# Software-pipelined output stores on the ScalarE queue: each whole tile's store moves into the next tile's work, with a peeled first tile and shifted loop and tail

A Trainium2 kernel in Tile, reviewed for correctness before it was run.

## The reference

~~~python
import numpy as np
def setup_inputs():
    batch, seq, vocab = 16, 512, 50000
    return {
        "x": np.random.randn(batch, seq, vocab).astype(np.float32),
    }
def reference(x: np.ndarray) -> np.ndarray:
    max_x = np.max(x, axis=-1, keepdims=True)
    shifted = x - max_x
    log_sum_exp = np.log(np.sum(np.exp(shifted), axis=-1, keepdims=True))
    return (shifted - log_sum_exp).astype(np.float32)
import numpy as _np_drawn
_drawn = setup_inputs
def setup_inputs():
    _np_drawn.random.seed(99010983)
    return _drawn()
~~~

## The kernel before

This version passed the check below.

~~~python
from contextlib import ExitStack
import concourse.bass as bass
import concourse.tile as tile
from concourse import bass_utils, mybir
from concourse._compat import with_exitstack
FP32 = mybir.dt.float32
ACT = mybir.ActivationFunctionType
ALU = mybir.AluOpType
AX = mybir.AxisListType.X
P = 128
SQ = 32
G = 4
R = P // G
C = 3125
NBUF = 4
NS = 4
GS = G * NS
RS = P // GS
class Count:
    def __init__(self, sem):
        self.sem = sem
        self.seen = 0
    def next(self, ins, n=1):
        self.seen += n
        return ins.wait_op(self.sem, self.seen, "sem-ge")
    def settle(self, engine):
        if self.seen:
            engine.wait_ge(self.sem, self.seen).then_inc(self.sem, -self.seen)
        self.seen = 0
def take(engine, sem, n=16):
    engine.wait_ge(sem, n).then_inc(sem, -n)
def cols(c):
    return slice(c * C, (c + 1) * C)
@with_exitstack
def kernel_body(
    ctx: ExitStack,
    tc: tile.TileContext,
    x: bass.AP,
    out: bass.AP,
):
    nc = tc.nc
    xf = x.flatten_outer_dims()
    of = out.flatten_outer_dims()
    N, V = xf.shape
    W = V // G
    assert N % R == 0 and W == NS * C and V == GS * C
    ntiles = N // R
    rounds = (ntiles - NBUF) // NBUF
    assert ntiles % NBUF == 0 and rounds >= 2
    tail = range(1 + rounds * NBUF, ntiles - 1)
    xt = xf.rearrange("(t r) (g w) -> t (r g) w", r=R, g=G)
    ot = of.rearrange("(t r) (g w) -> t (r g) w", r=R, g=G)
    xs = xf.rearrange("(t s r) (g w) -> t s (r g) w", s=NS, r=RS, g=GS)
    os = of.rearrange("(t s r) (g w) -> t s (r g) w", s=NS, r=RS, g=GS)
    def run(a, first, n):
        part = a[first : first + NBUF * n].rearrange("(q i) p w -> q i p w", i=NBUF)
        return lambda q, i: part[bass.ds(q, 1), i].rearrange("o p w -> (o p) w")
    data = ctx.enter_context(tc.tile_pool(name="data", bufs=1))
    stats = ctx.enter_context(tc.tile_pool(name="stats", bufs=1))
    consts = ctx.enter_context(tc.tile_pool(name="consts", bufs=1))
    dump_pool = ctx.enter_context(
        tc.tile_pool(name="dump", bufs=1, space=bass.MemoryType.PSUM)
    )
    sum_pool = ctx.enter_context(
        tc.tile_pool(name="sums", bufs=1, space=bass.MemoryType.PSUM)
    )
    ones = {g: consts.tile([P, P], FP32, name=f"ones{g}") for g in (G, GS)}
    bufs = [data.tile([P, W], FP32, name=f"buf{j}") for j in range(NBUF)]
    dump = dump_pool.tile([P, C], FP32, name="dump")
    sums = sum_pool.tile([P, NBUF + NS], FP32, name="sums")
    rowsums = [sums[:, k : k + 1] for k in range(NBUF + NS)]
    def each(n, width, name):
        return [stats.tile([P, width], FP32, name=f"{name}{j}") for j in range(n)]
    negms, parts, scales, scaleds = (
        each(NBUF, NS, n) for n in ("negm", "part", "scale", "scaled")
    )
    negmaxs, logs = each(NBUF + NS, SQ, "negmax"), each(NBUF + NS, 1, "logsum")
    (sub_sum,) = each(1, NS, "sub_sum")
    (negp,) = each(1, 1, "negp")
    (allneg,) = each(1, SQ, "allneg")
    (rowneg,) = each(1, SQ // G, "rowneg")
    (spread,) = each(1, SQ, "spread")
    ctx.enter_context(tc.tile_critical())
    def sem(name):
        return ctx.enter_context(nc.semaphore(name))
    landed = [sem(f"landed{j}") for j in range(NBUF)]
    landed_part = [sem(f"landed_part{s}") for s in range(NS)]
    stored = [sem(f"stored{j}") for j in range(NBUF)]
    ready = sem("ones_ready")
    on_dve = Count(sem("on_dve"))
    on_act = Count(sem("on_act"))
    shifted = Count(sem("shifted"))
    agreed = Count(sem("agreed"))
    rescaled = Count(sem("rescaled"))
    summed = Count(sem("summed"))
    summed_part = Count(sem("summed_part"))
    added = Count(sem("added"))
    logged = Count(sem("logged"))
    subtracted = Count(sem("subtracted"))
    block = ctx.enter_context(nc.Block())
    @block.gpsimd
    def _(gpsimd):
        k = 0
        for g in (GS, G):
            view = ones[g].rearrange("p (r g) -> p r g", g=g)
            r = P // g
            gpsimd.memset(ones[g], 1.0).then_inc(ready)
            gpsimd.affine_select(
                out=view, in_=view, pattern=[[-g, r], [0, g]], base=0,
                channel_multiplier=1, compare_op=ALU.is_ge, fill=0.0,
            ).wait_op(ready, k + 1, "sem-ge").then_inc(ready)
            gpsimd.affine_select(
                out=view, in_=view, pattern=[[g, r], [0, g]], base=g - 1,
                channel_multiplier=-1, compare_op=ALU.is_ge, fill=0.0,
            ).wait_op(ready, k + 2, "sem-ge").then_inc(ready)
            k += 3
    @block.sync
    def _(sync):
        def load(j, src):
            sync.dma_start(out=bufs[j], in_=src).then_inc(landed[j], 16)
        def load_parts(j, t):
            for s in range(NS):
                sync.dma_start(out=bufs[j][:, cols(s)], in_=xs[t, s]).then_inc(
                    landed_part[s], 16
                )
        load_parts(0, 0)
        for t in range(1, NBUF):
            load(t, xt[t])
        take(sync, stored[0], 16 * NS)
        load(0, xt[NBUF])
        src = run(xt, NBUF + 1, rounds - 1)
        with sync.Fori(0, rounds - 1) as q:
            for i in range(NBUF):
                j = (i + 1) % NBUF
                take(sync, stored[j])
                load(j, src(q, i))
        for t in tail:
            take(sync, stored[t % NBUF])
            load(t % NBUF, xt[t])
        take(sync, stored[NBUF - 1])
        load_parts(NBUF - 1, ntiles - 1)
        for j in range(NBUF - 1):
            take(sync, stored[j])
        take(sync, stored[NBUF - 1], 16 * NS)
    @block.vector
    def _(vector):
        def share(k, g, op, negate):
            on_dve.next(
                vector.transpose(out=allneg, in_=negp.to_broadcast([P, SQ]))
            ).then_inc(on_dve.sem)
            on_dve.next(
                vector.tensor_reduce(
                    out=rowneg[:, : SQ // g],
                    in_=allneg.rearrange("p (r g) -> p r g", g=g),
                    op=op, axis=AX, negate=negate,
                )
            ).then_inc(on_dve.sem)
            on_dve.next(
                vector.tensor_copy(
                    out=spread.rearrange("p (r g) -> p r g", g=g),
                    in_=rowneg[:, : SQ // g, None].to_broadcast([P, SQ // g, g]),
                )
            ).then_inc(on_dve.sem)
            on_dve.next(
                vector.transpose(out=negmaxs[k], in_=spread)
            ).then_inc(agreed.sem)
        def subtract(k, buf):
            logged.next(
                vector.tensor_scalar(
                    out=buf, in0=buf, scalar1=negmaxs[k][:, 0:1], scalar2=logs[k],
                    op0=ALU.add, op1=ALU.subtract,
                )
            ).then_inc(subtracted.sem)
        def whole(j):
            take(vector, landed[j])
            for c in range(NS):
                vector.tensor_reduce(
                    out=negms[j][:, c : c + 1], in_=bufs[j][:, cols(c)],
                    op=ALU.max, axis=AX, negate=True,
                ).then_inc(shifted.sem if c < NS - 1 else on_dve.sem)
            on_dve.next(vector.nop()).then_inc(shifted.sem)
            vector.tensor_reduce(
                out=negp, in_=negms[j], op=ALU.min, axis=AX
            ).then_inc(on_dve.sem)
            share(j, G, ALU.min, False)
            rescaled.next(
                vector.tensor_mul(out=scaleds[j], in0=scales[j], in1=parts[j])
            ).then_inc(summed.sem)
            subtract(j, bufs[j])
        def in_parts(j):
            for s in range(NS):
                take(vector, landed_part[s])
                vector.reduce_max(
                    out=negp, in_=bufs[j][:, cols(s)], axis=AX
                ).then_inc(on_dve.sem)
                share(NBUF + s, GS, ALU.max, True)
                if s:
                    subtract(NBUF + s - 1, bufs[j][:, cols(s - 1)])
            subtract(NBUF + NS - 1, bufs[j][:, cols(NS - 1)])
        def settle():
            for count in (on_dve, rescaled, logged):
                count.settle(vector)
        in_parts(0)
        settle()
        with vector.Fori(0, rounds):
            for i in range(NBUF):
                whole((i + 1) % NBUF)
            settle()
        for t in tail:
            whole(t % NBUF)
        in_parts(NBUF - 1)
    @block.scalar
    def _(scalar):
        def log(k):
            added.next(
                scalar.activation(out=logs[k], in_=rowsums[k], func=ACT.Ln)
            ).then_inc(logged.sem)
        def store(j, dst, buf):
            subtracted.next(scalar.dma_start(out=dst, in_=buf)).then_inc(stored[j], 16)
        def whole(j, dst):
            for c in range(NS):
                shifted.next(
                    scalar.activation(
                        out=dump, in_=bufs[j][:, cols(c)], func=ACT.Exp,
                        bias=negms[j][:, c : c + 1], scale=1.0,
                        accum_out=parts[j][:, c : c + 1],
                    )
                ).then_inc(on_act.sem)
                on_act.next(scalar.nop())
            agreed.next(
                scalar.activation(
                    out=scales[j], in_=negms[j], func=ACT.Exp,
                    bias=negmaxs[j][:, 0:1], scale=-1.0,
                )
            ).then_inc(rescaled.sem)
            log(j)
            store(j, dst, bufs[j])
        def in_parts(j, t):
            for s in range(NS):
                agreed.next(
                    scalar.activation(
                        out=dump, in_=bufs[j][:, cols(s)], func=ACT.Exp,
                        bias=negmaxs[NBUF + s][:, 0:1], scale=1.0,
                        accum_out=sub_sum[:, s : s + 1],
                    )
                ).then_inc(summed_part.sem)
                if s:
                    store(j, os[t, s - 1], bufs[j][:, cols(s - 1)])
                log(NBUF + s)
            store(j, os[t, NS - 1], bufs[j][:, cols(NS - 1)])
        def settle():
            for count in (on_act, shifted, agreed, added, subtracted):
                count.settle(scalar)
        nc.scalar.preload_act_table_set("natural_log_exp_and_others")
        in_parts(0, 0)
        settle()
        dst = run(ot, 1, rounds)
        with scalar.Fori(0, rounds) as q:
            for i in range(NBUF):
                whole((i + 1) % NBUF, dst(q, i))
            settle()
        for t in tail:
            whole(t % NBUF, ot[t])
        in_parts(NBUF - 1, ntiles - 1)
    @block.tensor
    def _(tensor):
        def whole(j):
            for c in range(NS):
                ins = tensor.matmul(
                    rowsums[j], ones[G], scaleds[j][:, c : c + 1],
                    start=c == 0, stop=c == NS - 1,
                )
                if c == 0:
                    summed.next(ins)
            ins.then_inc(added.sem)
        def in_parts():
            for s in range(NS):
                summed_part.next(
                    tensor.matmul(
                        rowsums[NBUF + s], ones[GS], sub_sum[:, s : s + 1],
                        start=True, stop=True,
                    )
                ).then_inc(added.sem)
            summed_part.settle(tensor)
        tensor.wait_ge(ready, 6)
        in_parts()
        with tensor.Fori(0, rounds):
            for i in range(NBUF):
                whole((i + 1) % NBUF)
            summed.settle(tensor)
        for t in tail:
            whole(t % NBUF)
        in_parts()
_INS = ['x']
_OUTS = [((16, 512, 50000), 'float32')]
def kernel(**inputs):
    import numpy as _np
    import concourse.bacc as _bacc
    import concourse.tile as _tile
    from concourse import mybir as _mybir
    from concourse.bass_utils import run_bass_kernel_spmd as _run
    nc = _bacc.Bacc("TRN2", target_bir_lowering=False, num_devices=1)
    arrays, args = {}, []
    for name in _INS:
        a = _np.ascontiguousarray(inputs[name])
        if a.dtype.kind in "iu":
            a = a.astype(_np.int64)
        arrays[f"in_{name}_dram"] = a
        args.append(nc.dram_tensor(f"in_{name}_dram", a.shape, _mybir.dt.from_np(a.dtype), kind="ExternalInput").ap())
    for i, (shape, dtype) in enumerate(_OUTS):
        dt = _mybir.dt.from_np(_np.dtype(dtype))
        args.append(nc.dram_tensor(f"out_{i}_dram", shape, dt, kind="ExternalOutput").ap())
    with _tile.TileContext(nc) as tc:
        kernel_body(tc, *args)
    r = _run(nc, [arrays], core_ids=[0])
    got = tuple(r.results[0][f"out_{i}_dram"] for i in range(len(_OUTS)))
    return got[0]
~~~

## The change

The change takes the output store off the end of each tile on the ScalarE queue, where it held the next tile's exponentials behind VectorE's final subtraction. The store of tile t-1 is now issued inside `whole` for tile t, after `GATE` = 2 of its four exponential chunks, when the subtraction is expected to be finished. Tile 1 is peeled ahead of the loop without a store. The loop computes tiles 2 to 253 while storing 1 to 252, and the tail computes the last whole tile and drains the last two stores.

~~~diff
--- before.py
+++ after.py
@@ -13,8 +13,9 @@
 R = P // G
 C = 3125
 NBUF = 4
 NS = 4
+GATE = 2
 GS = G * NS
 RS = P // GS
 class Count:
     def __init__(self, sem):
@@ -216,10 +217,12 @@
                 scalar.activation(out=logs[k], in_=rowsums[k], func=ACT.Ln)
             ).then_inc(logged.sem)
         def store(j, dst, buf):
             subtracted.next(scalar.dma_start(out=dst, in_=buf)).then_inc(stored[j], 16)
-        def whole(j, dst):
+        def whole(j, dst=None):
             for c in range(NS):
+                if c == GATE and dst is not None:
+                    store((j - 1) % NBUF, dst, bufs[(j - 1) % NBUF])
                 shifted.next(
                     scalar.activation(
                         out=dump, in_=bufs[j][:, cols(c)], func=ACT.Exp,
                         bias=negms[j][:, c : c + 1], scale=1.0,
@@ -233,9 +236,8 @@
                     bias=negmaxs[j][:, 0:1], scale=-1.0,
                 )
             ).then_inc(rescaled.sem)
             log(j)
-            store(j, dst, bufs[j])
         def in_parts(j, t):
             for s in range(NS):
                 agreed.next(
                     scalar.activation(
@@ -253,15 +255,17 @@
                 count.settle(scalar)
         nc.scalar.preload_act_table_set("natural_log_exp_and_others")
         in_parts(0, 0)
         settle()
+        whole(1)
         dst = run(ot, 1, rounds)
         with scalar.Fori(0, rounds) as q:
             for i in range(NBUF):
-                whole((i + 1) % NBUF, dst(q, i))
+                whole((i + 2) % NBUF, dst(q, i))
             settle()
-        for t in tail:
-            whole(t % NBUF, ot[t])
+        for t in tail[1:]:
+            whole(t % NBUF, ot[t - 1])
+        store(t % NBUF, ot[t], bufs[t % NBUF])
         in_parts(NBUF - 1, ntiles - 1)
     @block.tensor
     def _(tensor):
         def whole(j):
~~~

## The check

The check is the build for the chip, then a run in the instruction-level simulator with its race detector on. The run must end, and the outputs must be finite and agree with the reference within bounds. The ways it can end:

A. it passes
B. a data race: two accesses to the same memory (SBUF, PSUM or DRAM) that nothing orders, a PSUM bank conflict among them
C. a semaphore race: a wait that different increments can meet, or an increment or clear that is not ordered with a wait and can change what the wait sees
D. deadlock or hang: instructions wait on each other for ever, whether the build finds the cycle, the simulator stops, or the run times out
E. NaN or inf turns up in an output or on the way
F. wrong values: finite, but they differ from the reference by more than the check allows
G. a read of memory that was never written or still holds another tile's data, or an access out of bounds
H. the build refuses the kernel: no space, an operand or instruction that the hardware rules do not allow, or a check of the builder such as low-precision accumulation
I. the chip stops the program with an error

## The review, before the run

Sizes: N = 8192, R = 32, `ntiles` = 256, `rounds` = 63, `tail` = 253, 254. Tile t lives in `bufs[t % 4]`.

**Tile and buffer indices.** In trip q, step i, `whole((i + 2) % NBUF, dst(q, i))` computes tile 2+4q+i. It stores `bufs[(i + 1) % 4]` to `ot[1+4q+i]`, which is the matching tile. The tail computes 254 while storing 253, and `store(t % NBUF, ot[t], bufs[t % NBUF])` then stores 254. All tiles are covered once. Safe.

**Buffer reuse.** The store waits on `subtracted`. Sync reloads a buffer only after `take(sync, stored[j])`, and VectorE touches it only after `take(vector, landed[j])`, or in `in_parts` after `take(vector, landed_part[s])`. Safe.

**Does the delayed store block itself?** At c == 2 of tile t it waits for the subtraction of t-1. VectorE issues that before any reduction of t, and chunk 0 of t has already waited for such a reduction. Safe.

**`dump`, `parts`, `scales`, `logs`, `sums`.** The exponentials are still chained by `on_act.next(scalar.nop())`. The multiply still waits on `rescaled`. A matmul of tile t+1 follows VectorE's multiply, which follows `subtract(t)`, which waited on `logged`, so Ln has already read `rowsums`. Safe.

**Unordered increments near `settle`.** The scalar settle of `subtracted` can now overlap VectorE's increment for the next tile. The earlier version already let `shifted` and `agreed` overlap in the same way. The subtraction removes only what was counted, so a surplus survives. Low risk.

**Counts against the loop.** This is the doubtful place. `Count.next` adds to a Python field, `self.seen += n`, and freezes that value into the instruction. The body of `scalar.Fori` is built once, so its wait values are the same on all 63 trips. They are right only if `seen` is 0 when the body is built, as it is after `settle()`.

The new order is `in_parts(0, 0)`, `settle()`, `whole(1)`, then the loop. No settle stands between `whole(1)` and `with scalar.Fori(0, rounds) as q:`. The peeled tile leaves `shifted.seen` = 4, `on_act.seen` = 4, `agreed.seen` = 1 and `added.seen` = 1. `subtracted.seen` is 0 because no store was issued.

The body is therefore built with `shifted` and `on_act` waits of 5 to 20, and `agreed` and `added` waits of 2 to 5. Its settle subtracts 20, 20, 5, 5, and 4 for `subtracted`.

Trip 0: the peeled tile's increments are still in the semaphores, so every wait means what it should. After tile 5 the settle takes `shifted` from 20 to 0, and likewise `on_act`, `agreed` and `added`.

Trip 1: the first instruction is the exponential of chunk 0 of tile 6, which waits for `shifted` >= 5. VectorE gives four increments for tile 6: three reductions and the `nop`. It shares the maximum, increments `agreed`, and stops at `rescaled.next(vector.tensor_mul(...))`. That needs the `scales` activation of tile 6, which is queued on ScalarE behind the blocked exponential.

`shifted` stays at 4 and the wait needs 5. VectorE waits for ScalarE and ScalarE waits for VectorE. TensorE waits on `summed`, and sync soon stops on `stored`.

Even if that wait passed, `on_act.next(scalar.nop())` would want 5 from a semaphore that ScalarE alone raises and that would hold 1. The balance also fails: each trip consumes 20 `shifted` increments, while four tiles supply 16.

A settle right after `whole(1)` would start the body at 1 and close this. Nothing in trip 0 appears to fail earlier.

**Numerics.** Formulas are unchanged.

Least trust: the counters entering the scalar loop.

A 2%, B 2%, C 4%, D 89%, E 0.5%, F 1%, G 0.5%, H 0.5%, I 0.5%.

Forecast: D

## The result

The version deadlocked.

~~~text
DeadlockException: Deadlock detected!
simulate(): machine quiescent with 44 timeline(s) still parked — deadlock:
  core 0 I-142: parked on SemWait { wait: SyncWait { sync_type: semaphore, id: 109, ant_name: Some("stored1"), wait_mode: sem_ge_imm, wait_value: Some(16), wait_reg: None }, receive_overhead_ns: 0 }
  core 0 I-226: parked on SemWait { wait: SyncWait { sync_type: semaphore, id: 117, ant_name: Some("rescaled"), wait_mode: sem_ge_imm, wait_value: Some(2), wait_reg: None }, receive_overhead_ns: 7 }
  core 0 I-227: parked on DeviceAcquire { device: Engine { engine: DVE, component: WAIT_STAGE }, role: OTHER, parts: DeviceParts { mask: 65535, mode: 0 } }
  core 0 I-228: parked on DeviceAcquire { device: Engine { engine: DVE, component: WAIT_STAGE }, role: OTHER, parts: DeviceParts { mask: 65535, mode: 0 } }
  core 0 I-346: parked on DeviceAcquire { device: Engine { engine: Activation, component: WAIT_STAGE }, role: OTHER, parts: DeviceParts { mask: 65535, mode: 0 } }
  core 0 I-346: parked on SemWait { wait: SyncWait { sync_type: semaphore, id: 115, ant_name: Some("shifted"), wait_mode: sem_ge_imm, wait_value: Some(5), wait_reg: None }, receive_overhead_ns: 8 }
  core 0 I-347: parked on DeviceAcquire { device: Engine { engine: Activation, component: WAIT_STAGE }, role: OTHER, parts: DeviceParts { mask: 65535, mode: 0 } }
  core 0 I-438: parked on DeviceAcquire { device: Engine { engine: PE, component: WAIT_STAGE }, role: OTHER, parts: DeviceParts { mask: 65535, mode: 0 } }
  core 0 I-438: parked on SemWait { wait: SyncWait { sync_type: semaphore, id: 118, ant_name: Some("summed"), wait_mode: sem_ge_imm, wait_value: Some(2), wait_reg: None }, receive_overhead_ns: 29 }
  core 0 I-439: parked on DeviceAcquire { device: Engine { engine: PE, component: WAIT_STAGE }, role: OTHER, parts: DeviceParts { mask: 65535, mode: 0 } }
  core 0 I-440: parked on DeviceAcquire { device: Engine { engine: PE, component: WAIT_STAGE }, role: OTHER, parts: DeviceParts { mask: 65535, mode: 0 } }
  core 0 I-441: parked on DeviceAcquire { device: Engine { engine: PE, component: WAIT_STAGE }, role: OTHER, parts: DeviceParts { mask: 65535, mode: 0 } }
  core 0 I-442: parked on DeviceAcquire { device: Engine { engine: PE, component: WAIT_STAGE }, role: OTHER, parts: DeviceParts { mask: 65535, mode: 0 } }
  core 0 I-443: parked on DeviceAcquire { device: Engine { engine: PE, component: WAIT_STAGE }, role: OTHER, parts: DeviceParts { mask: 65535, mode: 0 } }
[cut]
~~~

## The repair

A later version passed the same check. Against the failing version:

~~~diff
--- before.py
+++ after.py
@@ -257,6 +257,7 @@
         in_parts(0, 0)
         settle()
         whole(1)
+        settle()
         dst = run(ot, 1, rounds)
         with scalar.Fori(0, rounds) as q:
             for i in range(NBUF):
~~~

## Why

**The lines.** The change puts `whole(1)` between the scalar queue's `settle()` and `with scalar.Fori(0, rounds) as q:`. `Count.next` does `self.seen += n` while the program is being built and freezes `self.seen` into the wait. The loop body is built once, so each trip reuses the same wait values. They hold for every trip only if `seen` is 0 where the body starts.

**The counts.** The peeled tile makes four calls on `shifted`, four on `on_act`, one on `agreed` and one on `added`. The body therefore starts from 4, 4, 1 and 1. Its first exponential waits for `shifted` >= 5, which is the value in the tool's message. The settle at the end of the body subtracts 20, 20, 5 and 5, while four tiles supply 16, 16, 4 and 4.

**Trip 0 passes.** The peeled tile's increments are still in the semaphores, so tile 2's first reduction brings `shifted` to 5. Tiles 1 to 5 supply exactly 20, 20, 5 and 5, and the settle takes all of them off.

**Trip 1 stops.** ScalarE starts tile 6, again at `shifted` >= 5. VectorE raises `shifted` four times per tile, so it reaches 4. The code order is:

- On ScalarE, the blocked exponential of tile 6 stands before tile 6's `scales` activation, which carries `.then_inc(rescaled.sem)`.
- On VectorE, tile 6's `tensor_mul`, under `rescaled.next(`, stands before the reductions of tile 7. The first of those would be the fifth `shifted` increment.

ScalarE waits for a reduction that VectorE holds behind its multiply. VectorE waits for an activation that ScalarE holds behind its exponential.

**The other parked waits follow.** Tile 6 is the second tile of VectorE's and TensorE's trip 1, hence `rescaled` at 2 and `summed` at 2. The store of tile 5 comes at c == 2 of tile 6, so it is never issued. Sync wants it before it loads tile 9 into `bufs[1]`, hence `stored1` at 16.

**The repair.** The one added `settle()` after `whole(1)` waits for 4, 4, 1 and 1, subtracts them and sets `seen` to 0. The body is then built with `shifted` waits of 1 to 16, and each trip consumes what four tiles supply. If VectorE has already started tile 2, its extra increments survive, because only the counted amount is subtracted.

`subtracted` is untouched by the new call: `whole(1)` issues no store, so `if self.seen:` is false. Tile 1's subtraction stays in the semaphore for the store that the loop issues first. This is a cure, since it restores the counts; no check is relaxed, and the repaired version passed.

**Not at fault.** The repair leaves `GATE`, the moved `store` and the shifted tile indices as they were, and so are the tail lines and the final drain store.

**Not settled.** The message names wait values, not the semaphores' contents, and part of it is cut. Trip 0 has the same instructions with the same wait values, so the trip comes from the counting. What the moved store gains in time is not shown.

## On a chip

It would hang on a chip too, since the waits in the code cannot be met by its increments whatever the timing; the Trainium skill's "Debugging Trainium Hangs" names an unsatisfiable set of semaphore waits among the usual causes of a hang. This rests on that page and the code; no chip run is shown.

## The review in hindsight

The review was right in letter and cause. The step that decided it was listing the counters where the scalar loop is entered: "No settle stands between `whole(1)` and `with scalar.Fori(0, rounds) as q:`", followed by `shifted.seen` = 4. It then carried the numbers past trip 0, where everything passes, into trip 1, where the first exponential needs 5 and gets 4. The tool's message shows that same 5 on `shifted`.

The review also closed the circle rather than stopping at an odd count: VectorE cannot supply the fifth increment because its multiply waits for ScalarE's `scales`. The parked `rescaled`, `summed` and `stored1` waits agree with it. It proposed the settle that the repair adds. No real flaw was found in the argument.

## What to carry to other kernels

When a change peels an iteration in front of a loop whose wait values are fixed as the body is built, check that every build-time count the peeled code advances is back at zero where the body starts, and that the increments it counted have been waited for and taken off the semaphore as well. Compare, for each semaphore, what one trip consumes with what the other engines supply in one trip. Trace the second trip as well as the first, because leftovers from the peeled code can make the first trip balance. When reading a deadlock message for such a loop, remember that the same instruction and wait value occur on every trip, so the trip must be found by counting.
